# A change to a kernel

A Trainium2 kernel in Tile. Each change is traced through the code before it is run; then its result is given, and at the end why.

## The inputs

From the reference program:

~~~python
D_MODEL = 1024
BATCH = 1
SEQ = 512
DEPTH = 1
GRID_W = 64
CTX_LEN = 256
EPS = 1e-6
MLA_HEADS = 4
MLA_Q_LORA = 256
MLA_KV_LORA = 128
MLA_NOPE = 128
MLA_ROPE = 64
MLA_V = 128
MLA_WIDTH = MLA_HEADS * MLA_V
ROPE_BASE = 10000.0
ATTN_BLOCK = 128
HG_HEADS = 4
HG_K = 128
HG_V = 64
HG_WIDTH = HG_HEADS * HG_V
HG_CHUNK = 64
FN_GROUPS = 4
FN_GROUP_DIM = 64
FN_WIDTH = FN_GROUPS * FN_GROUP_DIM
MIX_WIDTH = MLA_WIDTH + HG_WIDTH + FN_WIDTH
FFN_HIDDEN = -(-8 * D_MODEL // (3 * 256)) * 256
O_CQ = 0
O_CKV = O_CQ + MLA_Q_LORA
O_KR = O_CKV + MLA_KV_LORA
O_HQ = O_KR + MLA_ROPE
O_HFF = O_HQ + HG_HEADS * HG_K
O_HFB = O_HFF + HG_HEADS * HG_K
O_HI = O_HFB + HG_HEADS * HG_K
O_HG = O_HI + HG_WIDTH
O_FN = O_HG + HG_WIDTH
IN_WIDTH = O_FN + FN_WIDTH
DEPTH_2 = 2
D_FF = 4 * D_MODEL
NORM_EPS = 1e-6
N_EVEN = (DEPTH_2 + 1) // 2
N_ODD = DEPTH_2 // 2
GDN_HEADS = 8
GDN_HEAD_DIM = 64
GDN_WIDTH = GDN_HEADS * GDN_HEAD_DIM
GDN_CONV = 4
GDN_CHUNK = 64
SC_CONV = 3
NSA_HEADS = 16
def setup_inputs(seed=0):
    out = dict(first_inputs(seed))
    for name, value in second_inputs(seed + 1).items():
        if name != "x":
            out[name + "_2"] = value
    return out
def setup_inputs(seed=0):
    import zlib
    import numpy as np
    out = dict(_drawn_inputs(seed))
    spreads = {}
    factors = {'norm1_g': 4.46,
     'q_norm_g': 8.0,
     'kv_norm_g': 8.0,
     'hg_norm_g': 7.572,
     'mix_norm_2': 38.477,
     'mlp_norm_2': 200.0,
     'final_norm_2': 190.141,
     'ev_o_norm_2': 200.0,
     'od_cmp_pos_2': 200.0,
     'norm2_g': 8.0,
     'od_cmp_k_w1_2': 23.272,
     'od_cmp_k_w2_2': 23.176,
     'od_w_in_2': 8.0,
     'od_cmp_v_w1_2': 8.0,
     'od_cmp_v_w2_2': 8.0,
     'od_w_out_2': 8.0}
    for name, (base, spread) in spreads.items():
        noise = np.random.default_rng([zlib.crc32(name.encode()), seed]).standard_normal(out[name].shape)
        drawn = base * np.exp(spread * noise) if base else spread * noise
        out[name] = jnp.asarray(drawn.astype(out[name].dtype))
    for name, factor in factors.items():
        out[name] = (out[name] * factor).astype(out[name].dtype)
    return out
~~~

## The kernel

This version passes the check below. Parts that the changes do not touch are left out, as marked.

~~~python
import math
from contextlib import ExitStack
from itertools import islice
import concourse.bass as bass
import concourse.tile as tile
from concourse import mybir
F32 = mybir.dt.float32
F32R = mybir.dt.float32r
U32 = mybir.dt.uint32
I32 = mybir.dt.int32
AF = mybir.ActivationFunctionType
OP = mybir.AluOpType
# ... lines 13 to 45 left out
class Body:
# ... lines 47 to 53 left out
    def tags(self, **k):
        for n, bufs in k.items():
            self.pools[n] = self.pool(n, bufs)
# ... lines 57 to 59 left out
    def t(self, tag, shape, dtype=F32, name=None):
        return self.pools[tag].tile(list(shape), dtype, name=name or tag, tag=tag)
# ... lines 62 to 91 left out
    def wplan(self, items, n=1):
        self.todo = iter(items)
        self.ahead = [self.wraw(*next(self.todo)) for _ in range(n)]
# ... lines 95 to 111 left out
    def fm(self, *a, **k):
        for _ in self.fmg(*a, **k):
# ... lines 114 to 131 left out
                n += 1
                for e in list(self.lights):
                    if due(e):
                        light(e)
                while need and need not in self.done:
                    force()
            while self.lights:
                force()
    def tm(self, *a, **k):
        for _ in self.tmg(*a, **k):
            pass
    def tmg(self, out, W, h, rows, cols=slice(None), k0=0, last=True):
        wh, wl = W
        kt = wh.shape[1]
        for k in range(kt):
            self.mm3(out, h[0](k0 + k)[:, rows], h[1](k0 + k)[:, rows], wh[:, k, cols], wl[:, k, cols],
                     k0 + k == 0, last and k == kt - 1)
            if k % 2:
                yield
    def parts(self, hi, lo, n):
        return [lambda k: hi[k // n][:, k % n], lambda k: lo[k // n][:, k % n]]
    def rsq(self, ss, n, v, r, a):
        nc = self.nc
        nc.vector.tensor_scalar(v, ss, 1.0 / n, 1e-6, op0=OP.mult, op1=OP.add)
        nc.vector.tensor_scalar(r.bitcast(I32), v.bitcast(I32), -0.5, float(0x5f3759df), op0=OP.mult, op1=OP.add)
        for _ in range(3):
            nc.vector.tensor_tensor(a, r, r, OP.mult)
            nc.vector.scalar_tensor_tensor(a, v, -0.5, a, op0=OP.mult, op1=OP.mult)
            nc.vector.scalar_tensor_tensor(r, a, 1.5, r, op0=OP.add, op1=OP.mult)
        return r
    def rsq_sm(self, ss, n, w):
        t = self.prs.tile([128, 3, 8], F32, name="rs", tag="rs")
        return self.rsq(ss, n, *[t[:, i, :w] for i in range(3)])
    def by_token(self, out, sq, n=1, sel=None):
        w = sq(0).shape[1] // 128
        sel = self.ones[:, 0:1] if sel is None else sel
        c = sel.shape[1]
        for t in range(w):
            for k in range(n):
                self.nc.tensor.matmul(out[:, c * t:c * t + c], sq(k)[:, t * 128:t * 128 + 128], sel, start=k == 0, stop=k == n - 1)
        return out[:, :c * w]
    def spread(self, out, r, D, lhs=None):
        w = r.shape[1]
        lhs = self.ones if lhs is None else lhs
        self.nc.vector.tensor_tensor(D.rearrange("p (t i) -> p t i", t=w), self.ident[:, None, :].to_broadcast([128, w, 128]),
                                     r[:, :, None].to_broadcast([128, w, 128]), OP.mult)
        for o in range(0, 128 * w, 512):
            e = min(o + 512, 128 * w)
            self.nc.tensor.matmul(out[:, o:e], lhs, D[:, o:e], start=True, stop=True)
    def vcol(self, n, i=None):
        v, (o, w) = (self.vec, VEC[n]) if n in VEC else (self.vec2, VEC2[n])
        return v[:, o:o + w] if i is None else v[:, o + i:o + i + 1]
    def phase(self):
        st = ExitStack()
        self.es = st
        return st
    def run(self):
        with ExitStack() as es:
            self.es = es
            self.pools = {}
            self.pc = self.pool("cst", 1)
            self.praw = self.pool("raw", 3)
            self.phi = self.pool("whi", 2)
            self.plo = self.pool("wlo", 2)
            self.psm_ = self.pool("sm", 12)
            self.prs = self.pool("rs", 2)
            self.tags(s=12, w=5)
            for ph in (self.block1, self.ffn1, self.gdn, self.mlp0, self.nsa, self.mlp1):
                if ph == self.ffn1:
                    self.pn = self.pool("pn", 1)
                    self.vec2 = self.pn.tile([128, NV2], F32, name="vec2")
                    self.nc.sync.dma_start(self.vec2, self.I["vec2"])
                with self.phase():
                    self.pools.pop("pt", None)
                    ph()
                self.es = es
                if self.stop == ph.__name__:
                    return
    def block1(self):
        self.tags(hp0=3, hp1=3, o=4)
        self.p1 = self.pool("p1", 1)
        outer = self.es
        with self.phase():
            self.tags(hw0=4, hw1=4, st0=3, st1=3, fc=2, V=2)
            self.psum(b=2, hb0=1, hb1=1, bb=2)
            self.block1_in(self.start())
        with self.phase():
            self.tags(s2=2)
            self.psum(b=2, bb=3)
            self.mla()
        self.es = outer
    def mod_piece(self, pm, g, k, half):
        nc = self.nc
        raw = self.praw.tile([128, 1024], F32, name="raw", tag="raw")
        c = g * 2048 + half * 1024
        nc.sync.dma_start(raw, self.I["w_mod"][k * 128:(k + 1) * 128, c:c + 1024])
        yield 6
        for j in range(2):
            q = 32 * (2 * half + j)
            nc.tensor.matmul(pm[q:q + 32, :], self.cs[:, k, :], raw[:, j * 512:(j + 1) * 512], start=k == 0, stop=k == 7)
        yield 1
    def mods(self):
        pm = self.bank2(name="pm")
        pm = [pm[:, :512], pm[:, 512:]]
        for g in (1, 2):
            for k in range(8):
                for half in range(2):
                    yield from self.mod_piece(pm[g - 1], g, k, half)
        self.mod1, self.mod2 = [self.mod_turn(pm[i], 1 + i) for i in range(2)]
    def mod_turn(self, pm, g):
        nc = self.nc
        sm = self.t("w", [128, 512], name="mods")
        nc.vector.tensor_copy(sm, pm)
        pt = self.bank((128, 4, 128), name="pmt")
        for a in range(4):
            nc.tensor.transpose(pt[:, a, :], sm[:, a * 128:(a + 1) * 128], self.ident)
        m = self.pc.tile([128, 4, 4, 2], F32, name=f"mod{g}")
        b = self.vcol("b_mod")[:, g * 16:(g + 1) * 16].rearrange("p (j a) -> p j a", j=4)
        for i in range(2):
            nc.vector.tensor_tensor(m[:, :, :, i], pt.rearrange("p a (j i) -> p j a i", j=4)[:, :, :, i], b, OP.add)
        return m.rearrange("p j a i -> p (j a) i")
    def start(self):
        nc, I = self.nc, self.I
        self.vec = self.pc.tile([128, NV], F32, name="vec")
        nc.sync.dma_start(self.vec, I["vec"])
        xt, ct = [self.t("s", [128, 4, 512]) for _ in range(2)], self.t("s", [128, 8, 256])
        for k in range(4):
            nc.sync.dma_start(xt[k // 2][:, 2 * (k % 2):2 * (k % 2) + 2], I["xT"][:, 2 * k:2 * k + 2])
        self.cs = self.p1.tile([128, 8, 32], F32, name="cs")
        nc.gpsimd.memset(self.cs, 0.0)
        nc.scalar.activation(self.cs[:, :, 0:2], self.vcol("cc").rearrange("p (k i) -> p k i", i=2), AF.Silu)
        cst = self.pc.tile([128, NCST], F32, name="cst")
        nc.sync.dma_start(cst, I["cst"])
        c = lambda n: cst[:, CST[n][0]:CST[n][0] + CST[n][1]]
        self.ident = c("ident")
        self.bones = c("bones")
        self.hgm = self.p1.tile([128, 2, 6, 32], F32, name="hgm")
        nc.sync.dma_start(self.hgm, I["hgm"])
        self.ones = self.pc.tile([128, 128], F32, name="ones")
        nc.gpsimd.memset(self.ones, 1.0)
        def mod_load(h):
            raw = [self.t("s", [128, 2, 2, 512], name="wmod") for _ in range(4)]
            for k in range(8):
                w = I["w_mod"][k * 128:(k + 1) * 128, :2048].rearrange("p (j c) -> p j c", j=2)
                nc.sync.dma_start(raw[k // 2][:, k % 2], w[:, :, 512 * h:512 * h + 512])
            return raw
        def mod_half(pm, raw, wait):
            for kk in range(4):
                for q in range(4):
                    nc.tensor.matmul(pm[32 * q:32 * q + 32], self.cs[:, 2 * kk + q // 2, :], raw[kk][:, q // 2, q % 2],
                                     start=kk == 0, stop=kk == 3)
                yield wait
        raw = [mod_load(0)]
        self.wplan(self.block1_weights(), 2)
        raw.append(mod_load(1))
        for k in range(2):
            nc.sync.dma_start(ct[:, 4 * k:4 * k + 4], I["cT"][:, 4 * k:4 * k + 4])
        def norm(src, n, eng, wait):
            sqs = self.t("s", [128, 4, 512], name="sq")
            acc = sqs[:, 2, :n]
            for k in range(8):
                sq = sqs[:, k % 2, :n] if k else acc
                nc.scalar.activation(sq, src(k), AF.Square)
                if k:
                    eng.tensor_tensor(acc, acc, sq, OP.add)
            yield wait
            bb = self.bank2(name="ss")
# ... lines 299 to 315 left out
        hx = [[self.t("s", [128, 4, 512], F32R, "hx") for _ in range(2)] for _ in range(2)]
# ... lines 317 to 343 left out
        def conditions():
# ... lines 345 to 347 left out
                if h == 0 and "xn" not in self.done:
                    yield "xn"
                modulate(0, range(4 * h, 4 * h + 4), lambda k: xt[k // 4][:, k % 4], self.hx)
                self.done.add(f"h{h}")
            hc = [self.t("s", [128, 8, 256], F32R, "hc") for _ in range(2)]
            self.hc = [lambda k, i=i: hc[i][:, k] for i in range(2)]
            yield from norm(lambda k: ct[:, k], 256, nc.vector, 20)
            modulate(1, range(8), lambda k: ct[:, k], self.hc)
            self.done.add("hc")
        return [tokens(), conditions()]
    def block1_weights(self):
        w_in, w_tm = [lambda a, b, n=n, s=s: [(n, i, *s) for i in range(a, b)] for n, s in (("w_in", (8, 128)), ("w_tm", (4, 256)))]
        return ([("w_q", i, 4, 256) for i in range(4)] + w_in(0, 4) + w_tm(0, 2) + w_in(4, 8) + w_in(12, 14) + w_in(8, 12) + w_tm(2, 4)
                + [("dft", i, 2, 512) for i in range(4)] + [("dftc", 0, 2, 128), ("w_fourier", 0, 2, 256)])
    def gate(self, d, m, z, F, zc, FC):
        nc = self.nc
        i = d * 4 + m
        for src, dst in ((z, F[:, :, m, :]), (zc, FC[:, :, m, :])):
            nc.scalar.activation(dst, src.rearrange("p (c t) -> p c t", t=128), AF.Sigmoid)
            nc.vector.tensor_scalar(dst, dst, self.lb[:, 1, i:i + 1], self.lb[:, 0, i:i + 1], op0=OP.mult, op1=OP.add)
    def block1_in(self, rest):
        nc = self.nc
        Vl = [self.t("V", [128, 3, 256]) for _ in range(2)]
        self.V = lambda c: Vl[c // 3][:, c % 3]
        self.oacc = [self.t("o", [128, 512]) for _ in range(2)]
        def gates(d):
            F, FC = self.t("s", [128, 4, 4, 128], name="F"), self.t("fc", [128, 2, 4, 128])
            for ms in ((0,), (1,), (2,), (3,)) if d else ((0, 1), (2,), (3,)):
                W, z = {}, {}
                for m in ms:
                    W[m], z[m] = self.wnext(), self.bank(name="z")
                    yield from self.fmg(z[m], W[m], 0, 128, self.hx)
                if ms[0] + d == 0:
                    yield "hc"
                for m in ms:
                    zc = self.bank(name="zc", tag="b" if d else f"hb{m % 2}")[:, :256]
                    yield from self.fmg(zc, W[m], 0, 128, self.hc)
                    self.gate(d, m, z[m], F, zc, FC)
            self.spawn(self.hg_direction(d, F, FC))
        def project(evac):
            z = self.bank(name="z")
            yield from self.fmg(z, self.wnext(), 0, 128, self.hx)
            evac(z)
        def token_major(ts, evac):
            W = [self.wnext() for i in range(2)]
            for t0 in range(0, len(ts), 2):
                z = [self.bank(name="zt")[:, :256] for _ in range(2)]
                for i in range(2):
                    for j, t in enumerate(ts[t0:t0 + 2]):
                        yield from self.tmg(z[j], W[i], self.hx if t < 4 else self.hc, slice((t % 4) * 128, (t % 4) * 128 + 128),
                                            k0=4 * i, last=i == 1)
                        if i:
                            evac(t, z[j])
        def heavy():
            self.Q = self.t("s", [128, 4, 4, 128], name="Q")
            z = [self.bank(name="z") for _ in range(2)] + [self.bank(name="z", tag=f"hb{i}") for i in range(2)]
            for i in range(2):
                yield f"h{i}"
                W = [self.wnext(None if i else nc.gpsimd) for _ in range(2)]
                for m in range(4):
                    yield from self.fmg(z[m], W[m // 2], m % 2 * 128, 128, self.hx, k0=4 * i, last=i == 1)
            for m in range(4):
                nc.scalar.activation(self.Q[:, :, m, :], z[m].rearrange("p (c t) -> p c t", t=128), AF.Silu)
            self.spawn(self.mods())
            yield from gates(0)
            yield from token_major((4, 5, 0, 1, 2, 3), lambda t, z: nc.vector.tensor_copy(self.V(t), z))
            yield from gates(1)
            self.sg = [self.t("o", [128, 512], name="sg") for _ in range(2)]
            for m in range(2):
                yield from project(lambda z: nc.scalar.activation(self.sg[m], z, AF.Silu))
            t = self.t("s", [128, 2, 768], name="ckv")
            self.ckv, self.kr = t[:, 0], t[:, 1]
            for m in range(2):
                W = self.wnext()
                z = self.bank2(name="z")
                yield from self.fmg(z[:, :512], W, 0, 128, self.hx)
                yield from self.fmg(z[:, 512:768], W, 0, 128, self.hc)
                nc.scalar.copy(t[:, m], z[:, :768])
            yield "d0"
            self.spawn(self.mla_keys())
# ... lines 428 to 435 stand in the diff
        self.weave(heavy(), rest)
    def hg_levels(self, d, KB, QA, F, n, score):
        nc = self.nc
        Tm = F
        T1, Tr = [self.t(f"hp{d}", [128, n * 64], name="T") for _ in range(2)]
        off = 0
        for l in range(7):
            m = 1 << l
            if score is not None:
                yield from score(l)
            tv = Tm.rearrange("p (b two) -> p b two", two=2)
            nb = n * 64 // m
            kv = KB.rearrange("p (b two m) -> p b two m", two=2, m=m)
            tb = lambda i: tv[:, :, i:i + 1].to_broadcast([128, nb, m])
            nc.vector.tensor_tensor(kv[:, :, d], kv[:, :, d], tb(1 - d), OP.mult)
            if QA is not None:
                qv = QA.rearrange("p (b two m) -> p b two m", two=2, m=m)
                nc.gpsimd.tensor_tensor(qv[:, :, 1 - d], qv[:, :, 1 - d], tb(d), OP.mult)
            if l == 0:
                Tn = T1
            else:
                Tn = Tr[:, off:off + nb]
                off += nb
            nc.vector.tensor_tensor(Tn, tv[:, :, 0], tv[:, :, 1], OP.mult)
            Tm = Tn
        return Tm
    def hg_advance(self, d, KBc, V, Tc, S):
        nc = self.nc
        pt = self.bank((128, 4, 128), name="kbt", tag=f"hb{d}")
        for h in range(4):
            nc.tensor.transpose(pt[:, h], KBc[:, h], self.ident)
        kt = self.t(f"hw{d}", [128, 4, 128], name="kt")
        nc.scalar.copy(kt, pt)
        yield 2
        po = self.bank(name="su", tag=f"hb{d}")[:, :256].rearrange("p (h v) -> p h v", h=4)
        for h in range(4):
            nc.tensor.matmul(po[:, h], kt[:, h], V[:, h * 64:(h + 1) * 64], start=True, stop=True)
        N = self.t(f"st{d}", [128, 4, 64])
        if S is None:
            nc.vector.tensor_copy(N, po)
        else:
            nc.vector.tensor_tensor(N, S, Tc[:, :, None].to_broadcast([128, 4, 64]), OP.mult)
            nc.vector.tensor_tensor(N, N, po, OP.add)
        yield 2
        return N
    def hg_direction(self, d, F4, FC):
        nc = self.nc
        KC = self.t(f"hp{d}", [128, 2, 4, 128], name="KC")
        nc.vector.tensor_scalar(KC, FC, -1.0, 1.0, op0=OP.mult, op1=OP.add)
        flat = lambda a: a.rearrange("p c h t -> p (c h t)")
        Tt = (yield from self.hg_levels(d, flat(KC), None, flat(FC), 8, None)).rearrange("p (c h) -> p c h", c=2)
        yield 12
        S = None
        for c in ((0, 1), (1, 0))[d]:
            S = yield from self.hg_advance(d, KC[:, c], self.V(4 + c), Tt[:, c], S)
        F, Q = flat(F4), flat(self.Q)
        KB, QA = self.t("s", [128, 2048], name="KB"), self.t("s", [128, 2048], name="QA")
        nc.vector.tensor_scalar(KB, F, -1.0, 1.0, op0=OP.mult, op1=OP.add)
        nc.gpsimd.tensor_tensor(QA, Q, F, OP.mult)
        Sd, S5 = self.t(f"hw{d}", [128, 16, 32], name="Sd"), self.t(f"hw{d}", [128, 16, 32], name="S5")
        k3, q3, a3 = (a.rearrange("p (i t) -> p i t", t=128) for a in (KB, Q, QA))
        def within(l, q):
            ps = self.bank((128, 16, 32), name="sc", tag=f"hb{d}")
            for i in range(16):
                for b in range(4):
                    r = slice(32 * b, 32 * b + 32)
                    nc.tensor.matmul(ps[r, i], k3[:, i, r], q[:, i, r], start=True, stop=True)
                if i % 4 == 3:
                    yield 1
            mask = self.hgm[:, d, l + 1][:, None, :].to_broadcast([128, 16, 32])
            if l < 0:
                nc.vector.tensor_tensor(Sd, ps, mask, OP.mult)
            else:
                nc.vector.copy_predicated(Sd, mask.bitcast(U32), ps)
            yield 5
        h6, S6 = slice(64 * d, 64 * d + 64), []
        def score(l):
            if l < 5:
                yield from within(l, a3)
            elif l == 5:
# ... lines 516 to 535 left out
        for c in order:
# ... lines 537 to 548 left out
            for pr in range(2):
                for i in range(2):
                    h = 2 * pr + i
                    nc.tensor.matmul(po[64 * i:64 * i + 64, pr], self.V(c)[:, h * 64:h * 64 + 64], ST[:, h],
# ... lines 553 to 563 left out
            if c != order[-1]:
                S = yield from self.hg_advance(d, k3[:, cc], self.V(c), Tt[:, c], S)
        self.done.add(f"d{d}")
    def hg_read(self):
# ... lines 568 to 571 left out
        sq = [self.t("w", [128, 512], name="sq") for _ in range(2)]
# ... lines 573 to 589 left out
    def fourier(self):
        nc = self.nc
        AB = [[], []]
        for x in range(2):
# ... lines 594 to 596 left out
            ps = [self.bank(name="ab") for _ in range(2)]
            for kk in range(2):
                ch, cl = self.wnext(nc.gpsimd)
                for f in range(2):
                    fs = slice(f * 128, f * 128 + 128)
                    for k in range(2):
                        self.mm3(ps[f], self.zf[0][:, 2 * kk + k, fs], self.zf[1][:, 2 * kk + k, fs], ch[:, k], cl[:, k],
# ... lines 604 to 630 left out
    def mla_keys(self):
        nc = self.nc
        cos, sin = [self.t("w", [128, 512], name="tab") for _ in range(2)]
# ... lines 634 to 636 left out
        sq, D1 = [self.t("hp0", [128, 768], name="kvs") for _ in range(2)]
# ... lines 638 to 683 left out
    def mla(self):
        nc = self.nc
        kvn, q = self.kvn, self.qn
        mV = [self.t("s2", [128, 3, 512], name="mV") for _ in range(2)]
# ... lines 688 to 714 left out
        def heavy():
# ... lines 716 to 730 left out
            xT = [self.t("s", [128, 4, 512], name="xT") for _ in range(2)]
# ... lines 732 to 831 left out
    def h_tiles(self):
        t = [[self.t("s", [128, 4, 512], F32R, "h") for _ in range(2)] for _ in range(2)]
# ... lines 834 to 841 left out
    def mlp(self, groups, hidden, down, evac, first=None):
        def up(js, first=None):
            hid = [self.t("s", [128, 4, 512], F32R, "hid") for _ in range(2)]
# ... lines 845 to 875 left out
    def rB(self):
        for _ in self.rB_steps():
# ... lines 878 to 895 left out
    def ffn1(self):
# ... lines 897 to 902 left out
        def hidden(j, hi, lo):
            z = [self.bank(name="gu", tag="c") for _ in range(2)]
# ... lines 905 to 919 left out
        def first(hid):
            z = [[self.bank(name="gu", tag="c") for _ in range(2)] for _ in range(2)]
# ... lines 922 to 1162 left out
        kb, qs, qg = [self.t("t2", [128, 512], name=n) for n in ("kb", "qs", "qg")]
# ... lines 1164 to 1200 left out
    def inverse(self, hf):
# ... lines 1202 to 1204 left out
        L = [self.t("l", [128, 16, 32], name=n) for n in ("MC", "Y", "X", "V")]
        MC, Y, X, V = L
# ... lines 1207 to 1215 left out
        for l in range(1, 5):
# ... lines 1217 to 1219 left out
            for lhs, rhs in ((ML, X), (V, Y)):
# ... lines 1221 to 1226 left out
                if lhs is ML:
                    nc.scalar.copy(V, ps)
# ... lines 1229 to 1239 left out
        for c in range(2):
            r = q4[2 * c + 1]
            nc.scalar.copy(V[r], ps[r])
        yield 2
        ps = self.bank((128, 16, 32), name="lv", tag="lv")
        for s in range(16):
            for c in range(2):
                r = q4[2 * c + 1]
                nc.tensor.matmul(ps[q4[2 * c], s], V[r, s], Y[r, s], start=True, stop=True)
# ... lines 1249 to 1256 left out
        self.ke.append([X.rearrange("p s i -> p (s i)"), V.rearrange("p s i -> p (s i)")])
    def scan(self, hf):
# ... lines 1259 to 1293 left out
        S = self.t("S", [128, 2, 2, 64])
# ... lines 1295 to 1335 left out
    def readout(self, hf):
# ... lines 1337 to 1346 left out
        if not self.cat:
            self.cat += [self.t("s", [128, 4, 512], F32R, "cat") for _ in range(2)]
# ... lines 1349 to 1360 left out
    def short_conv(self, j):
        nc, cb = self.nc, self.cb
        if j == 0:
            cb += [self.t("s", [128, 4, 512], F32R, "cat") for _ in range(2)]
# ... lines 1365 to 1436 left out
    def nsa(self):
# ... lines 1438 to 1451 left out
        self.X = [self.t("s", [128, 4, 512], name="X2") for _ in range(2)]
        self.VA = [self.t("s", [128, 4, 4, 128], F32R, name="VA") for _ in range(2)]
# ... lines 1454 to 1506 left out
    def nsa_v(self, i):
        W = [self.wload("w_nv", 2 * i + j, 4, 256) for j in range(2)]
        for t in range(4):
# ... lines 1510 to 1514 left out
            V = self.VA[i][:, t]
            self.split(V[:, :, :64], V[:, :, 64:], v.rearrange("p (g d) -> p g d", g=4))
            self.done.add(f"v{i}{t}")
    def nsa_k(self, half, i):
        nc = self.nc
        if i == 0:
            self.KS += [self.t("s", [128, 2, 2, 512], F32R, name="KS") for _ in range(2)]
# ... lines 1522 to 1538 left out
    def nsa_units(self):
        nc = self.nc
        S, V = [], []
        for g in range(4):
            for j in range(2):
                for qt in range(4):
# ... lines 1545 to 1549 left out
                    V += [at + (blocks[i:i + 2], i == 0, i == len(blocks) - 2) for i in range(0, len(blocks), 2)]
        P, PT = {}, {}
        need = [max(i for i, s in enumerate(S) if s[:3] == v[:3] and any(b[0] in s[3] for b in v[3])) for v in V]
        ends = [max(i for i, v in enumerate(V) if s[:3] == v[:3] and any(b[0] in s[3] for b in v[3])) for s in S]
        def turn(n):
            g, j, qt, blocks = V[n][:4]
            pt = self.bank((128, 2, 2, 128), name="pt", tag="pt")
            PT[n] = [self.t("PT", [128, 2, 256], F32R) for _ in range(2)]
# ... lines 1558 to 1561 left out
        def values(n):
            g, j, qt, blocks, first, last = V[n]
# ... lines 1564 to 1589 left out
        for m in range(-4, len(V) + lag):
            if 0 <= m < len(V):
                turn(m)
            if m >= lag:
                g = V[m - lag][0]
# ... lines 1595 to 1598 left out
            while n < len(S) and (m >= -2 and n <= need[min(m + 2, len(V) - 1)] or n < 1.1 * (m + 6) and sum(e > m for e in ends[:n]) < 6):
# ... lines 1600 to 1640 left out
    def compress(self, X):
# ... lines 1642 to 1650 left out
        for i in range(2):
            pm = [self.bank((128, 4, 31), name="hid", tag="S") for _ in range(2)]
# ... lines 1653 to 1715 left out
    def nsa_scores(self, g, j, qt, br, heads, P):
# ... lines 1717 to 1720 left out
        S = self.bank((128, w, 512 // w), name="S", tag="S")
# ... lines 1722 to 1889 left out
~~~

## The check

Each version is built for the chip and then run in the instruction-level simulator with its race detector on. The run must end, and the outputs must be finite and agree with the reference within bounds. A version can fail by a data race, a semaphore race, a deadlock, NaN or inf, wrong values, a read of memory that it has not written, or a refusal by the build. The simulator fills memory that was never written with NaN and refuses most reads of bytes that still belong to an earlier tile. Tile gives a tile its slot at its first write; tiles of one tag take their slots in the order in which the code first writes them, while other ready work may be reordered; a deadlock over slots is found when the kernel is built.

## Change 1, to the kernel above

~~~diff
--- before.py
+++ after.py
@@ -428,8 +428,7 @@
             self.cq = self.t("s", [128, 4, 512], name="cq")
             for m in range(2):
                 yield from project(lambda z: nc.scalar.copy(self.cq[:, m], z))
-            zf = self.t("s", [128, 2, 4, 256], F32R, name="zf")
-            self.zf = [zf[:, 0], zf[:, 1]]
+            self.zf = [self.t("fc", [128, 4, 256], F32R, name="zf") for _ in range(2)]
             yield from token_major(range(4), lambda t, z: self.split(self.zf[0][:, t], self.zf[1][:, t], z))
             self.spawn(self.mla_queries())
             yield from self.fourier()
~~~

### Trace

1. The diff has one hunk, in `heavy()` of `block1_in`. Removed: one tile `zf` `[128, 2, 4, 256]` F32R of tag `s`, with two views as `self.zf`. Added: two tiles `[128, 4, 256]` F32R of tag `fc`, held as a list. No PSUM bank, weight order, loop or explicit semaphore is altered.

2. Sizes. `tags(hw0=4, hw1=4, st0=3, st1=3, fc=2, V=2)` gives `fc` two slots. The present user is `FC`, `self.t("fc", [128, 2, 4, 128])`: 2·4·128·4 = 4096 bytes per partition. A new tile has 4·256·4 = 4096 bytes. The slot maximum stays 4096, so SBUF does not grow. Tag `s` keeps its 8192-byte slots (4·512·4) and loses one allocation.

3. Slot order in `fc`. First writes come in this order: `FC` of `gates(0)`, `FC` of `gates(1)`, then `zf[0]` and `zf[1]`, written by `self.split(self.zf[0][:, t], self.zf[1][:, t], z)` for t = 0. Two slots hold the first two tiles. Tile three waits for one `FC` to be released, tile four for the other.

4. Are both `FC` tiles released before `zf` needs them? Readers of `FC` in `hg_direction`: `nc.vector.tensor_scalar(KC, FC, ...)` and `hg_levels(d, flat(KC), None, flat(FC), 8, None)`. In `hg_levels`, `Tm = F` is `FC` only at l = 0: `tb(1 - d)` and the product into `T1` read it, and then `Tm = Tn` moves to `T1`. At l = 1 and l = 6 the reads are of `T1` and `Tr`. After level 0 nothing printed reads `FC`.

5. Could these reads be written into the program only after the `zf` writes? With `score` None, `hg_levels` yields nothing, so the first resumption of `hg_direction` emits all `FC` reads before `yield 12`. For d = 0, heavy executes `yield "d0"` before `cq` and `zf`, and the weave forces work until `d0` is in `self.done`. That closes slot one.

6. For d = 1 there is no `yield "d1"` ahead of `zf`. After `gates(1)` spawns it, heavy runs two `sg` projections, two `ckv` turns of two `fmg` each, the `d0` wait and two `cq` projections. Each of these yields in `fmg`, and the weave runs `for e in list(self.lights): if due(e): light(e)` at heavy steps. The bodies of `due` and `spawn` are left out, but one resumption of the light is sufficient over this long stretch. The first-resumption work needs `FC` and three `hp1` tiles (`KC` and two `T`), with `hp1=3`; all three are fresh slots for direction 1. No operand of it depends on `zf`.

7. Overwrite question: does `zf[0]` destroy an `FC` still being read? The `fc` tiles are distinct allocations, and Tile's release depends on every accessor, so the split write receives waits on the vector reads of step 4 and the scalar and vector writes of `gate`. No race follows.

8. Lifetime of `zf`. It is written in `token_major(range(4), ...)`, with t = 0, 1, then 2, 3, and all four columns are filled. Then `fourier` reads `self.zf[0][:, 2 * kk + k, fs]`: 2·kk + k runs 0 to 3, `fs` is 0:128 or 128:256. Shape `[128, 4, 256]` covers this, and each value was written. `fourier` runs inside `heavy`, hence within the phase owning the `fc` pool; `mla()` in the following phase shows no read of `zf`.

9. Would another `fc` tile be needed while `zf` is live? Printed lines name `fc` only in `tags`, in `gates` and here. `gates` is not run again. Parts of `fourier` are left out, and no guess is made about them.

10. Operands. `self.zf[0]` was a view `[128, 4, 256]` and is now a tile of that shape; the indexing `[:, t]` gives `[128, 256]`, matching `z` sliced `[:, :256]`. The dtype stays F32R, so the split and `mm3` operands are unchanged. Partition starts stay 0. The hi and lo halves were disjoint regions and are now disjoint tiles.

11. Effect on tag `s`. `Q`, two `F`, `KB`, `QA`, `ckv` and `cq` keep their order; `zf` no longer takes one of 12 slots, so later `s` tiles wait for one fewer predecessor. No wait cycle is added there.

12. Weighing. The riskiest new access is the first write of `zf[1]` into the slot of direction 1's `FC`. It is closed by `Tm = Tn` after level 0 and by those reads all standing before `yield 12`. The remaining doubt is the unseen pacing of the weave and the unseen part of `fourier`. The forecast is a pass; a slot deadlock would be the likeliest failure.

Verdict before the run: it passes the check (chance of passing: 87 in 100).

### Result

The version passed the check.

## Why change 1 passed

A near version was refused by the build:

~~~text
ValueError: Not enough space for pool "zf" with 8 kb per partition, max_allocated=0 in MemoryType.SB. There was 0.21875 kb per partition left
  Pool allocated at kernel.py:53
  line 1887, in kernel: Body(tc, I, O).run()
  line 189, in run: with ExitStack() as es:
~~~

From that version to this one:

~~~diff
--- before.py
+++ after.py
@@ -213,5 +213,5 @@
         outer = self.es
         with self.phase():
-            self.tags(hw0=4, hw1=4, st0=3, st1=3, fc=2, V=2, zf=1)
+            self.tags(hw0=4, hw1=4, st0=3, st1=3, fc=2, V=2)
             self.psum(b=2, hb0=1, hb1=1, bb=2)
             self.block1_in(self.start())
@@ -429,6 +429,5 @@
             for m in range(2):
                 yield from project(lambda z: nc.scalar.copy(self.cq[:, m], z))
-            zf = self.t("zf", [128, 2, 4, 256], F32R)
-            self.zf = [zf[:, 0], zf[:, 1]]
+            self.zf = [self.t("fc", [128, 4, 256], F32R, name="zf") for _ in range(2)]
             yield from token_major(range(4), lambda t, z: self.split(self.zf[0][:, t], self.zf[1][:, t], z))
             self.spawn(self.mla_queries())
~~~

The riskiest access is the `split` write into the two `fc` slots that earlier held the `FC` tiles of directions 0 and 1. Each new half is 4·256·4 = 4096 bytes per partition, exactly the size of `[128, 2, 4, 128]`, so `fc=2` still reserves 8 KiB.

The `FC` tiles are finished by then. `hg_levels` reads `FC` through `Tm = F` only at level 0. After `Tm = Tn`, the reads go to `T1` and `Tr`. With `score` None there is no yield inside that call, so all `FC` reads stand before `yield 12`. For direction 0, `yield "d0"` places them ahead of the `zf` writes. For direction 1 the pacing code is not printed, and the pass shows that the slot came free. Tile's tracking of every accessor orders the rewrite.

The rule from the message is that every pool must fit in what remains of SBUF per partition. The near version kept one `[128, 2, 4, 256]` tile but gave it a new pool with `zf=1`: 2·4·256·4 = 8192 bytes, the 8 kb named, against 0.21875 kb (224 bytes) left. Dropping `zf=1` and drawing both halves from `fc` needs no new pool.

On a chip. No chip run of this version is shown, and a pass in the simulator leaves that open.

The trace in hindsight. The forecast was right. Steps 2 and 4 decided it: equal 4096-byte tiles in two existing slots, and `FC` dead after level 0. Step 6 rested on the left-out bodies of `due` and `spawn` when it took one resumption of direction 1 as certain over the stretch; the result settles that doubt for the build and simulator, as it does the left-out part of `fourier` in step 9. Step 2 noted that SBUF does not grow, which is the very point on which the near version was refused.

To carry over. When a tile moves to another tag, compare its bytes with that tag's slot and find the last read of each earlier tile there. Giving it a pool of its own instead adds its full size to a budget that may have only bytes left.
